# A change to a kernel

A Trainium2 kernel in raw Bass. Each change is traced through the code before it is run; then its result is given, and at the end why.

## The inputs

From the reference program:

~~~python
D_MODEL = 1024
BATCH = 1
SEQ = 256
DEPTH = 2
DEC_BATCH = 8
DEC_SEQ = 8
PAST_LEN = 2048
PAGE_SIZE = 128
MIX_WIDTH = D_MODEL
A_WIDTH = MIX_WIDTH // 2
B_WIDTH = MIX_WIDTH - A_WIDTH
CHUNK_A = 128
A_HEADS = 4
A_HEAD_DIM = A_WIDTH // A_HEADS
B_EXPAND = 128
B_HEADS = B_WIDTH // B_EXPAND
B_DK = B_EXPAND
B_DV = B_WIDTH // B_HEADS
B_QK = B_HEADS * B_DK
CHUNK_B = 64
IN_COLS = 2 * A_WIDTH + 2 * B_QK + 2 * B_WIDTH
SPLITS = [A_WIDTH, 2 * A_WIDTH, 2 * A_WIDTH + B_QK, 2 * A_WIDTH + 2 * B_QK, 2 * A_WIDTH + 2 * B_QK + B_WIDTH]
D_FF = 2816
N_EXPERTS = 8
TOP_K = 2
N_DENSE = (DEPTH + 1) // 2
N_MOE = DEPTH // 2
ALPHA = (2.0 * DEPTH) ** 0.25
BETA = (8.0 * DEPTH) ** -0.25
LN_EPS = 1e-5
RMS_EPS = 1e-6
kernel_name = "hymba_gmlp_hgrn2_deepnorm_adaln_moe_step"
_drawn_inputs = setup_inputs
def setup_inputs(seed: int = 0) -> dict:
    key = jax.random.key(seed)
    ks = jax.random.split(key, 32)
    def nrm(k, shape, scale):
        return jax.random.normal(k, shape, jnp.float32) * scale
    d = D_MODEL
    gate_offset = jnp.concatenate([jnp.zeros((2 * d,), jnp.float32), jnp.ones((d,), jnp.float32),
                                   jnp.zeros((2 * d,), jnp.float32), jnp.ones((d,), jnp.float32)])
    return {
        'x_prompt': nrm(ks[0], (BATCH, SEQ, d), 1.0),
        'x_sample': nrm(ks[1], (DEC_BATCH, DEC_SEQ, d), 1.0),
        'state_hgrn': nrm(ks[2], (DEPTH, DEC_BATCH, B_HEADS, B_DK, B_DV), 0.5),
        'c_prompt': nrm(ks[3], (BATCH, d), 1.0),
        'c_sample': nrm(ks[4], (DEC_BATCH, d), 1.0),
        'w_ada': nrm(ks[5], (DEPTH, d, 6 * d), 0.2 * d ** -0.5),
        'b_ada': nrm(ks[6], (DEPTH, 6 * d), 0.02) + gate_offset,
        'w_in': nrm(ks[7], (DEPTH, d, IN_COLS), d ** -0.5),
        'w_out': nrm(ks[8], (DEPTH, MIX_WIDTH, d), BETA * MIX_WIDTH ** -0.5),
        'a_ln_w': 1.0 + nrm(ks[9], (DEPTH, A_WIDTH), 0.02),
        'a_ln_b': nrm(ks[10], (DEPTH, A_WIDTH), 0.02),
        'a_ws': nrm(ks[11], (DEPTH, A_HEADS, CHUNK_A, CHUNK_A), CHUNK_A ** -0.5),
        'a_bs': 1.0 + nrm(ks[12], (DEPTH, A_HEADS, CHUNK_A), 0.02),
        'lb_logits': nrm(ks[13], (DEPTH, B_QK), 0.5),
        'b_norm_w': 1.0 + nrm(ks[14], (DEPTH, B_DV), 0.02),
        'ln1_w': 1.0 + nrm(ks[15], (DEPTH, d), 0.02),
        'ln1_b': nrm(ks[16], (DEPTH, d), 0.02),
        'ln2_w': 1.0 + nrm(ks[17], (DEPTH, d), 0.02),
        'ln2_b': nrm(ks[18], (DEPTH, d), 0.02),
        'w_ff_gate': nrm(ks[19], (N_DENSE, d, D_FF), d ** -0.5),
        'w_ff_up': nrm(ks[20], (N_DENSE, d, D_FF), d ** -0.5),
        'w_ff_down': nrm(ks[21], (N_DENSE, D_FF, d), BETA * D_FF ** -0.5),
        'w_router': nrm(ks[22], (N_MOE, d, N_EXPERTS), d ** -0.5),
        'e_gate': nrm(ks[23], (N_MOE, N_EXPERTS, d, D_FF), d ** -0.5),
        'e_up': nrm(ks[24], (N_MOE, N_EXPERTS, d, D_FF), d ** -0.5),
        'e_down': nrm(ks[25], (N_MOE, N_EXPERTS, D_FF, d), BETA * D_FF ** -0.5),
    }
def setup_inputs(seed=0):
    import zlib
    import numpy as np
    out = dict(_drawn_inputs(seed))
    spreads = {}
    factors = {'a_ln_w': 8.018, 'a_ln_b': 8.204, 'a_bs': 4.836, 'b_norm_w': 6.038}
    for name, (base, spread) in spreads.items():
        noise = np.random.default_rng([zlib.crc32(name.encode()), seed]).standard_normal(out[name].shape)
        drawn = base * np.exp(spread * noise) if base else spread * noise
        out[name] = __import__('jax').numpy.asarray(drawn.astype(out[name].dtype))
    for name, factor in factors.items():
        out[name] = (out[name] * factor).astype(out[name].dtype)
    return out
~~~

## The kernel

This version passes the check below. Parts that the changes do not touch are left out, as marked.

~~~python
from contextlib import ExitStack
import concourse.bass as bass
from concourse import mybir
ALU = mybir.AluOpType
ACT = mybir.ActivationFunctionType
AX = mybir.AxisListType
F32 = mybir.dt.float32
F32R = mybir.dt.float32r
I32 = mybir.dt.int32
P = 128
class Signal:
    def __init__(self, sem, per=1, base=0):
        self.sem, self.per, self.base = sem, per, base
    def at(self, turn, i=0):
        return turn * self.per + (self.base + i + 1)
def hybrid_trunk(nc, x_prompt, x_sample, state_hgrn, c_prompt, c_sample, w_ada, b_ada, w_in, w_out,
# ... lines 17 to 19 left out
    D = x_prompt.shape[2]
# ... lines 21 to 36 left out
    VTILES = [(0, 0, P), (1, P, P), (2, TP, TS)]
# ... lines 38 to 40 left out
    CW = 256
    SLOT = KD * CW
    NFC = DFF // CW
    LEVELS = [64, 32, 16, 8, 4, 2, 1]
    NL = len(LEVELS) + 1
    assert TP == 2 * P and D == NFC * 0 + KD * P and DEPTH == 2 and DFF % CW == 0 and DS == 8
    WIN_ORDER = [6, 7, 4, 5, 8, 9, 2, 3, 0, 1, 10, 11]
    ADA_A = 2 * KD * P // CW
    NADA = 6 * D // CW
    NWIN = len(WIN_ORDER)
    NWO = D // CW
    RAW, SPL = 4, 3
    FFN_ORDER = [("gate", 0), ("up", 0)]
    for c in range(1, NFC):
        FFN_ORDER += [("gate", c), ("up", c), ("down", c - 1)]
# ... lines 56 to 58 left out
    parts = [w // CW for _, w in EB]
    MOE_ORDER = []
    for e in range(NE):
        for b in range(NEB):
            MOE_ORDER += [(e, "gate", b, i) for i in range(parts[b])]
# ... lines 64 to 72 left out
    MOE_AT = {key: i for i, key in enumerate(MOE_ORDER)}
    NR = len(MOE_ORDER)
    split_keys = [("win", 0, c) for c in WIN_ORDER] + [("wout", 0, c) for c in range(NWO)]
    split_keys += [(k, 0, c) for k, c in FFN_ORDER]
    split_keys += [("win", 1, c) for c in WIN_ORDER] + [("wout", 1, c) for c in range(NWO)]
    split_index = {key: i for i, key in enumerate(split_keys)}
    NSPLIT = len(split_keys)
# ... lines 80 to 114 stand in the diff
            return c.enter_context(nc.sbuf_tensor(name, shape, dt))
        def signal(name, per=1, base=0):
            return Signal(ctx.enter_context(nc.semaphore(name)), per, base)
        raw = sb("raw_ring", [P, RAW, SLOT])
        w_hi = sb("w_hi", [P, SPL, SLOT], F32R)
        w_lo = sb("w_lo", [P, SPL, SLOT], F32R)
        xT = sb("xT", [P, KD, T])
        ident = sb("ident", [P, P])
# ... lines 123 to 138 left out
        wide = sb("wide", [P, 2 * CW])
        nmean = wide[:, 0:T]
# ... lines 141 to 157 left out
            S = sb("S", [P, H, T], c=c1)
# ... lines 159 to 178 left out
        with ExitStack() as c2:
            accT = sb("accT", [P, KD, T], c=c2)
# ... lines 181 to 198 left out
            before = sb("before", [P, P], c=c2)
# ... lines 200 to 222 left out
        bank = [ctx.enter_context(nc.psum_tensor(f"bank{i}", [P, 512], F32)) for i in range(8)]
# ... lines 224 to 226 left out
        prep_in = signal("prep_in")
# ... lines 228 to 233 left out
        raw_in = [signal(f"raw_in{i}") for i in range(RAW + 2)]
        hi_ready = signal("hi_ready")
        lo_ready = signal("lo_ready")
        ada_used = signal("ada_used")
        ada_row = signal("ada_row")
        ada_T = signal("ada_T")
        ada_sum = signal("ada_sum")
# ... lines 241 to 305 left out
        var_ready = signal("var_ready", 2)
# ... lines 307 to 364 left out
        def chunk_source(kind, l, c):
            if kind == "ada":
                return tiled(w_ada[l])[:, c % 2 * KD // 2:(c % 2 + 1) * KD // 2, c // 2 * 2 * CW:(c // 2 + 1) * 2 * CW]
            if kind == "win":
                return tiled(w_in[l])[:, :, c * CW:(c + 1) * CW]
            if kind == "wout":
                return tiled(w_out[l])[:, :, c * CW:(c + 1) * CW]
            if kind == "gate":
                return tiled(w_ff_gate[0])[:, :, c * CW:(c + 1) * CW]
            if kind == "up":
                return tiled(w_ff_up[0])[:, :, c * CW:(c + 1) * CW]
            return tiled(w_ff_down[0])[:, 2 * c:2 * c + 2, :]
        def slot_as(slot, kind):
            if kind == "down":
                return slot.rearrange("p (j n) -> p j n", n=D)
            return slot.rearrange("p (k n) -> p k n", n=2 * CW if kind == "ada" else CW)
        def expert_source(e, kind, b, i):
# ... lines 382 to 385 left out
            return tiled((e_gate if kind == "gate" else e_up)[0, e])[:, k0:k0 + nk, c0:c0 + w]
# ... lines 387 to 389 left out
        def moe_raw(i):
            return (MOE_RAW0 + i) % RAW
        def raw_slot(s):
            if s < RAW:
                return raw[:, s, :]
            return st[:].rearrange("p a b v -> p (a b v)") if s == RAW else kdsp[:]
        @block.sync
        def _(sp):
            def load(key, s, old):
                if old and old[0] == "ada":
                    sp.wait_ge(ada_used.sem, old[1] + 1)
                elif old:
                    sp.wait_ge(lo_ready.sem, old[1] + 1)
                what = ("ada",) + divmod(key[1], NADA) if key[0] == "ada" else split_keys[key[1]]
# ... lines 404 to 406 left out
            for n in range(4):
                load(*loads[n])
# ... lines 409 to 416 left out
            for n in range(4, len(loads)):
                load(*loads[n])
# ... lines 419 to 423 left out
            def experts(rd):
                for i in range(RAW, NR + RAW):
                    expert_load(i % NR, rd * NR + (NSPLIT + i - RAW + 1))
            for i in range(RAW):
                expert_load(i, NSPLIT + i - RAW + 1)
# ... lines 429 to 432 left out
            for n, (half, t) in enumerate((half, t) for half in range(2) for t in range(NT)):
                t0, nt = TILES[t]
                cols = slice(D // 2 * half, D // 2 * (half + 1))
                if n < RAW:
                    sp.wait_ge(raw_in[n].sem, rounds * (16 * NR // RAW) + 16 * (RAW_USES[n] + 1))
# ... lines 438 to 442 left out
        def _(pool):
# ... lines 444 to 448 left out
            link(pool.memset(ident[:], 0.0))
            link(pool.affine_select(out=ident[:], in_=ident[:], compare_op=ALU.not_equal, fill=1.0, base=0,
# ... lines 451 to 468 left out
            link(pool.tensor_copy(rep8[:].rearrange("p (b s) -> p b s", s=DS),
                                  ident[0:DS, 0:DS].unsqueeze(1).to_broadcast([DS, NB, DS])))
# ... lines 471 to 492 left out
            for l in range(DEPTH):
# ... lines 494 to 502 left out
                    pool.dma_start(states[h], state_hgrn[l, :, h].rearrange("b d v -> d b v")).then_inc(st_in[h].sem, 16)
                if l:
                    state_in(0)
                    state_in(1)
                pool.memset(S[:], 0.0).then_inc(consts.sem, 1)
                pool.wait_ge(ws_read.sem, ws_read.at(l, 0))
# ... lines 509 to 515 stand in the diff
                pool.dma_start(chunkv_prompt[l, 0], vtok[:, 1, :]).then_inc(cv_out.sem, 16)
                pool.dma_start(chunkv_sample[l].rearrange("b s a -> (b s) a"), vtok[0:TS, 2, :]).then_inc(cv_out.sem, 16)
                pool.wait_ge(lvl_done.sem, lvl_done.at(l, NL - 2))
                state_in(2)
                pool.wait_ge(qk_ready.sem, qk_ready.at(l))
                state_in(3)
                pool.wait_ge(sp_ready.sem, sp_ready.at(l, 1))
# ... lines 523 to 554 left out
        def loaded(eng, key):
            s, value = landed[key]
            eng.wait_ge(raw_in[s].sem, value)
            return raw_slot(s)
        def chunk_end(key):
            kind, l, c = key
            if kind == "win":
                w = WIN_ORDER.index(c)
                tiles = sum(NT if WIN_ORDER[v] // 2 in (1, 4) else 2 for v in range(w + 1))
                return proj.sem, proj.at(l, tiles - 1)
            if kind == "wout":
                return wo_mm.sem, wo_mm.at(l, 2 * c + 1)
            if kind == "gate":
                return g_mm.sem, g_mm.at(c, 1)
            if kind == "up":
                return u_mm.sem, u_mm.at(c, 1)
# ... lines 571 to 577 stand in the diff
            return (0, 7, 3, 4)[f] if p == 0 else 0
        sel, comb, posm = lg[:, 3], lg[:, 5], lg[:, 6]
        TOP_K = 2
        MW = P + 2 * NE
        NROWS = 7 * DEPTH + 1
        def sum_banks(i):
            return (bank[1], bank[2]) if i else (bank[7], bank[6])
        @block.tensor
        def _(pe):
# ... lines 587 to 593 left out
                return pe.matmul(out, wl, xh, start=False, stop=stop)
            adas = [0]
            def ada(i):
                w = slot_as(loaded(pe, ("ada", i)), "ada")
                p, half = divmod(i, 2)
                before_it = [j for j in range(p) if ada_bank(j) == ada_bank(p)]
                if half == 0 and before_it:
# ... lines 601 to 606 stand in the diff
                                     start=(half == 0), stop=(half == 1))
                last.then_inc(ada_used.sem, 1)
                if half == 0 and p - adas[0] == 1:
                    ada_turn()
            def ada_turn():
# ... lines 612 to 618 stand in the diff
                for i in group_ada.get((w, m), []) if l == 0 else []:
                    ada(i)
            def split_chunk(key):
                i = split_index[key]
                pe.wait_ge(lo_ready.sem, i + 1)
                return [slot_as(b[:, i % SPL, :], key[0]) for b in (w_hi, w_lo)]
            n_proj = [0]
# ... lines 626 to 628 left out
            def win_first(l):
                parts_ = [(split_chunk(("win", l, WIN_ORDER[w])), w, m) for w in range(2) for m in range(2)]
                for kk in range(KD):
                    if kk % 2 == 0:
                        pe.wait_ge(h_lo.sem, h_lo.at(l, kk // 2))
                    for (wh, wl), w, m in parts_:
                        cols = slice(m * P, (m + 1) * P)
                        last = split_mm(bank[1 + 2 * w + m][:, 0:T], act_hi[:, kk, :], act_lo[:, kk, :],
                                        wh[:, kk, cols], wl[:, kk, cols], kk == 0, kk == KD - 1)
                        if kk == KD - 1:
# ... lines 639 to 644 stand in the diff
                tok = WIN_ORDER[w] // 2 in (1, 4)
                for m in range(NT if tok else 2):
                    pe.wait_ge(proj_read.sem, n_proj[0] - 1)
                    b = proj_bank(n_proj[0])
                    for kk in range(KD):
                        if tok:
                            t0, n = TILES[m]
                            last = split_mm(b[0:n, 0:CW], act_hi[:, kk, t0:t0 + n], act_lo[:, kk, t0:t0 + n],
# ... lines 653 to 660 left out
                    if (l, w, m) == (0, NWIN - 1, 0):
                        ada_turn()
# ... lines 663 to 687 left out
            def turn_x(n):
# ... lines 689 to 693 left out
                for kk in range(4):
                    f0 = (4 * (n % 2) + kk) * P
                    last = pe.transpose(bank[1 + n % 2][:, kk * nt:(kk + 1) * nt], xtok[0:nt, t, f0:f0 + P],
                                        ident[0:nt, 0:nt])
# ... lines 698 to 700 left out
            for kk in range(KD):
                last = pe.transpose(bank[3][:, kk * NC:(kk + 1) * NC], crow[:, kk * P:(kk + 1) * P], ident[0:NC, 0:NC])
            last.then_inc(first_T.sem, 1)
            pe.wait_ge(first_read.sem, 1)
            for i in range(ADA_A):
                ada(i)
# ... lines 707 to 709 left out
                if i == 5:
                    pe.wait_ge(rows_in.sem, 16 * NROWS)
                    for l in range(DEPTH):
                        last = pe.transpose(bank[4][:, l * NV:(l + 1) * NV], vrow[:, l, :], ident[0:NV, 0:NV])
                    last.then_inc(first_T.sem, 1)
            ada_turn()
            for l in range(DEPTH):
                for w in range(NWIN):
                    if w == 0:
                        win_first(l)
                    elif w > 1:
# ... lines 721 to 726 stand in the diff
                    if w == 4:
                        pe.wait_ge(ws_masked.sem, l + 1)
                        for h in range(H):
                            last = pe.matmul(bank[7][0:TS, h * TS:(h + 1) * TS], rep8[:],
                                             wsT[0:DS, h, 0:DS].unsqueeze(1).to_broadcast([DS, NB, DS]),
                                             start=True, stop=True)
                        last.then_inc(ws_T.sem, 1)
                    if w > NWIN - NL:
                        level(l, w - (NWIN - NL) - 1)
# ... lines 736 to 749 left out
                for t, t0, n in VTILES:
                    for h in range(H):
                        last = pe.transpose(bank[3 + t][0:n, h * P:(h + 1) * P], k[:, h, t0:t0 + n], ident[:])
# ... lines 753 to 794 left out
                def turn_back(t):
                    _, t0, n = VTILES[t]
                    pe.wait_ge(on_ready.sem, on_ready.at(l, t))
                    for h in range(H):
                        last = pe.transpose(bank[(1, 2, 5)[t]][:, h * n:(h + 1) * n], vtok[0:n, t, h * P:(h + 1) * P],
                                            ident[0:n, 0:n])
# ... lines 801 to 827 left out
                    half_out(j, 0)
                    half_out(j, 1)
                    sums(l, 0, j - 2)
                    if j in (2, 4, 6):
                        pe.wait_ge(st_new.sem, st_new.at(l, j // 2 - 1))
                        new_states(j // 2, bank[3:5])
# ... lines 834 to 839 stand in the diff
                        if kk % 2 == 0:
                            pe.wait_ge(h_lo.sem, h_lo.at(0, 4 + kk // 2))
                        for n, ((wh, wl), b, done) in enumerate(first):
                            cols = slice(n % 2 * P, (n % 2 + 1) * P)
                            last = split_mm(bank[b][:, 0:T], act_hi[:, kk, :], act_lo[:, kk, :], wh[:, kk, cols], wl[:, kk, cols],
# ... lines 845 to 850 stand in the diff
                            pe.wait_ge(a_lo.sem, a_lo.at(c))
                            for m in range(KD):
                                i = KD * c + m
                                if KD * (NFC - 2) <= i - 3:
                                    pe.wait_ge(d_read.sem, i - 2 - KD * (NFC - 2))
                                elif i >= 3:
# ... lines 857 to 867 left out
                        done, read, b0 = (g_mm, g_read, 1) if kind == "gate" else (u_mm, a_ready, 3)
                        for m in range(2):
                            pe.wait_ge(read.sem, read.at(c - 1, m))
                            for kk in range(KD):
                                last = split_mm(bank[b0 + m][:, 0:T], act_hi[:, kk, :], act_lo[:, kk, :],
                                                wh[:, kk, m * P:(m + 1) * P], wl[:, kk, m * P:(m + 1) * P],
                                                kk == 0, kk == KD - 1)
# ... lines 875 to 880 stand in the diff
                if i >= 4:
                    pe.wait_ge(h2_lo.sem, i - 3)
                for kk in range(4):
                    for r0, r1, t0 in rows_of[t]:
                        last = pe.matmul(bank[1 + i % 4][r0:r1, kk * P:(kk + 1) * P], hf[:, 4 * half + kk, t0:t0 + r1 - r0],
                                         ident[:], start=True, stop=True)
# ... lines 887 to 897 left out
            for t in range(NT):
                for r0, r1, t0 in rows_of[t]:
                    last = pe.matmul(bank[5][r0:r1, 384 + t * NE:384 + (t + 1) * NE], lgT[:, t0:t0 + r1 - r0], ident[0:NE, 0:NE],
                                     start=True, stop=True)
            last.then_inc(rt_T.sem, 1)
            def places():
                pe.wait_ge(sel_ready.sem, 1)
                pe.wait_ge(order_ready.sem, 1)
                for t, t0, n in VTILES:
                    for u in range(t):
                        pe.matmul(bank[6][:, t * NE:(t + 1) * NE], ones[:], sel[:, u, :], start=(u == 0), stop=False)
                    for r0, r1, _ in rows_of[t]:
# ... lines 910 to 939 left out
            def slots(rd, e, kind, b, part):
                i = MOE_AT[e, kind, b, part]
                pe.wait_ge(lo_ready.sem, rd * NR + (NSPLIT + i + 1))
                return [expert_slot(a, (NSPLIT + i) % SPL, kind, b) for a in (w_hi, w_lo)]
            def gate_up(rd, e, kind, b, part):
                n = NEB * e + b
                wh, wl = slots(rd, e, kind, b, part)
                if part == 0 and n >= 2:
                    if kind == "gate":
# ... lines 949 to 951 left out
                if (kind, b, part) == ("gate", 0, 0) and e % 2 == 0:
                    pe.wait_ge(xg_lo_ready.sem, xg_lo_ready.at(rd, NF * (e // 2) + NF - 1))
                out = bank[(1 if kind == "gate" else 3) + b % 2][:, 0:EB[b][1]]
# ... lines 955 to 961 left out
            def turn(rd, e, b):
# ... lines 963 to 966 left out
                for j in range(EB[b][1] // P):
                    last = pe.transpose(bank[7][:, j * P:(j + 1) * P], aa2[:, b % 2, j * P:(j + 1) * P], ident[:])
# ... lines 969 to 1006 left out
            def experts(rd):
# ... lines 1008 to 1011 left out
                for e in range(NE):
                    more = e < NE - 2
                    gate_up(rd, e, "gate", 0, 0)
                    if e:
                        turn(rd, e - 1, NEB - 1)
                    gate_up(rd, e, "gate", 0, 1)
# ... lines 1018 to 1024 left out
                    for b in range(1, NEB):
                        if b > 1:
                            turn(rd, e, b - 1)
                        gate_up(rd, e, "gate", b, 0)
# ... lines 1029 to 1034 left out
                        if parts[b] == 2:
                            gate_up(rd, e, "gate", b, 1)
# ... lines 1037 to 1064 left out
            def turn_out(m, t):
                _, t0, n = VTILES[t]
                half, kk = divmod(m, 4)
                last = pe.transpose(bank[OUT_BANK[NT * half + t]][0:n, kk * P:(kk + 1) * P], xT[:, m, t0:t0 + n], ident[:])
# ... lines 1069 to 1078 left out
        def _(act):
# ... lines 1080 to 1085 left out
            def make_hi(upto):
                while done[0] <= min(upto, NSPLIT - 1):
# ... lines 1088 to 1090 left out
                        act.wait_ge(*chunk_end(split_keys[i - SPL]))
                    act.activation(w_hi[:, i % SPL, :], slot, ACT.Copy).then_inc(hi_ready.sem, 1)
                    done[0] += 1
            def ada_rows(i):
                p, half = divmod(i, 2)
                if half == 0:
                    return
# ... lines 1098 to 1104 stand in the diff
                    act.activation(lnx[:, 2, :], sum_banks(i)[0][:, 0:T], ACT.Copy, scale=1.0 / P).then_inc(sh_ready.sem, 1)
                    act.activation(warm[:], eps[:, 0:1], ACT.Sqrt)
                act.wait_ge(dev_ready.sem, dev_ready.at(l, KD * i + m))
                if m >= 2:
                    act.wait_ge(sq_used.sem, sq_used.at(l, KD * i + m - 2))
                act.activation(lnx[:, m % 2, :], xT[:, m, :], ACT.Square).then_inc(sq_ready.sem, 1)
            def deviation(l, i):
                act.wait_ge(sum_mm.sem, sum_mm.at(l, i))
                a = sum_banks(i)[0][:, 0:T]
                act.activation(lnx[:, 3, :], a, ACT.Copy, scale=1.0 / D).then_inc(md_ready.sem, 1)
                act.activation(lnx[:, 2, :], a, ACT.Square, scale=1.0 / D).then_inc(msq_ready.sem, 1)
                act.wait_ge(var_ready.sem, var_ready.at(l, i))
                act.activation(nmean[:], nmean[:], ACT.Sqrt, bias=eps[:, 0:1]).then_inc(sd_ready.sem, 1)
            def tokens_high(i):
                half, t = H2[i]
                act.wait_ge(h2_T.sem, i + 1)
                act.activation(tok_hi[:, t, 512 * half:512 * half + 512], bank[1 + i % 4][:, :], ACT.Copy).then_inc(h2_hi.sem, 1)
            def modulated(l, i, out):
                sh, sc = 3 * KD * i, 3 * KD * i + KD
                for a in range(4):
# ... lines 1125 to 1137 left out
                    if (l, i) != (DEPTH - 1, 1):
# ... lines 1139 to 1141 left out
                        act.activation(act_hi[:, ks, :], out[:, ks, :], ACT.Copy).then_inc(h_hi.sem, 1)
# ... lines 1143 to 1146 left out
            def expert_hi(rd, first, upto):
                for i in range(first, min(upto, NR - 1) + 1):
                    s = moe_raw(i)
                    act.wait_ge(raw_in[s].sem, rd * (16 * NR // RAW) + 16 * (RAW_USES[s] + i // RAW + 1))
                    if i >= SPL:
                        act.wait_ge(w_used.sem, w_used.at(rd, i - SPL))
                    act.activation(w_hi[:, (NSPLIT + i) % SPL, :], raw[:, s, :], ACT.Copy).then_inc(hi_ready.sem, 1)
            act.wait_ge(crow_in.sem, 16 * 2)
            act.activation(crow[:], crow[:], ACT.Silu).then_inc(crow_silu.sem, 1)
            for i in range(6):
                ada_rows(i)
            act.wait_ge(vec_ready.sem, 1)
            act.activation(lt[:, 2:4, :], lt[:, 0:2, :], ACT.Exp).then_inc(lt_exp.sem, 1)
            ada_rows(6)
            ada_rows(7)
            make_hi(0)
# ... lines 1163 to 1168 stand in the diff
                    what, half = WIN_ORDER[w] // 2, WIN_ORDER[w] % 2
                    for i in [j for kk in range(KD) for j in group_ada.get((0, kk), [])] if (l, w) == (0, 0) else []:
                        ada_rows(i)
                    for m in range(NT if what in (1, 4) else 2):
                        act.wait_ge(proj.sem, evs[0] + 1)
                        b = bank[1 + evs[0] % NEV if evs[0] % NEV < 4 else 1 + evs[0] % 2]
                        evs[0] += 1
                        if what in (1, 4):
                            t0, n = TILES[m]
                            dst = (vtok if what == 1 else itok)[0:n, m, half * CW:(half + 1) * CW]
                            src, func = b[0:n, 0:CW], ACT.Gelu if what == 1 else ACT.Copy
# ... lines 1180 to 1185 left out
                        for i in group_ada.get((w, m), []) if l == 0 and w > 1 else []:
                            ada_rows(i)
                    if w == 1:
                        for i in group_ada[1, 0] if l == 0 else []:
                            ada_rows(i)
                    if w == 2:
                        act.wait_ge(ws_T.sem, ws_T.at(l, 0))
                        act.activation(wsT[:].rearrange("p h t -> p (h t)"), bank[7][:, :], ACT.Copy).then_inc(ws_read.sem, 1)
# ... lines 1194 to 1209 left out
                for t, t0, n in VTILES:
                    act.wait_ge(kd_T.sem, kd_T.at(l, t))
                    act.activation(kd[0:n, t, :], bank[3 + t][0:n, :], ACT.Copy).then_inc(kd_ready.sem, 1)
                act.wait_ge(sp_mm.sem, sp_mm.at(l, 0))
                act.activation(kdsp[:, NT * AW:SLOT], bank[6][:, :], ACT.Copy).then_inc(sp_ready.sem, 1)
                act.wait_ge(mx_read.sem, mx_read.at(l, 2))
                act.activation(act_hi[:, 0:H, :], ug[:, 0:H, :], ACT.Copy).then_inc(mix_hi.sem, 1)
                base = split_index[("wout", l, 0)]
# ... lines 1218 to 1226 left out
                def mixed(t):
                    _, t0, n = VTILES[t]
                    act.wait_ge(ob_ready.sem, ob_ready.at(l, t))
                    act.activation(act_hi[:, H:2 * H, t0:t0 + n], ug[:, H:2 * H, t0:t0 + n], ACT.Copy).then_inc(mix_hi.sem, 1)
# ... lines 1231 to 1241 left out
                for h in range(H):
                    act.wait_ge(qs_mm.sem, qs_mm.at(l, h))
                    for b in range(NB):
                        c0 = TP + (b + 1) * DS - 1
                        last = act.activation(states[h][:, b, :], states[h][:, b, :], ACT.Copy, scale=fe[:, h, c0:c0 + 1])
                    last.then_inc(st_kept.sem, 1)
                for j in range(KD):
                    make_hi(base + j // 2 + 2)
                    if j >= 2:
                        squares(l, 0, j - 2)
# ... lines 1252 to 1259 stand in the diff
                        for m in range(2):
                            act.wait_ge(g_mm.sem, g_mm.at(c, m))
                            if c:
                                act.wait_ge(a_ready.sem, a_ready.at(c - 1, m))
                            act.activation(sil[:, m * T:(m + 1) * T], bank[1 + m][:, 0:T], ACT.Silu).then_inc(g_read.sem, 1)
                        make_hi(at[("up", c + 1)] if c < NFC - 1 else at[("down", c)])
                        act.wait_ge(a_ready.sem, a_ready.at(c, 1))
                        if c > 1:
                            act.wait_ge(d_mm.sem, d_mm.at(c - 2, KD - 1))
                        act.activation(dT_hi[c % 2].rearrange("p j t -> p (j t)"), aa[:, :], ACT.Copy).then_inc(a_hi.sem, 1)
                        make_hi(at[("down", c)])
                    make_hi(at[("down", NFC - 1)] + 2)
# ... lines 1272 to 1277 stand in the diff
            act.activation(spread[:, 0:2, 0:P], ident[:].unsqueeze(1).to_broadcast([P, 2, P]), ACT.Copy)
            act.activation(spread[0:TS, 2, P - TS:P], ident[0:TS, 0:TS], ACT.Copy).then_inc(spread_ready.sem, 1)
            tokens_high(3)
            act.wait_ge(rt_sub.sem, 1)
            act.activation(lg[:, 1], lg[:, 1], ACT.Exp).then_inc(rt_exp.sem, 1)
            tokens_high(4)
            tokens_high(5)
            def gathered(rd, p, f):
                act.wait_ge(gx_mm.sem, gx_mm.at(rd, NF * p + f))
                act.activation(xg_hi[p % 2][:, 2 * f:2 * f + 2, :].rearrange("p k s -> p (k s)"),
                               bank[gather_bank(p, f)][:, :], ACT.Copy).then_inc(xg_hi_ready.sem, 1)
# ... lines 1289 to 1297 left out
            def turned(rd, e, b):
# ... lines 1299 to 1303 left out
                act.activation(aT_hi[:].rearrange("p j s -> p (j s)")[:, 0:w], bank[7][:, 0:w], ACT.Copy).then_inc(ea_hi.sem, 1)
            def weighted(rd, e):
# ... lines 1306 to 1308 left out
                for half in range(2):
                    act.activation(y_hi[:, 512 * half:512 * half + 512], bank[5 + half][:, :], ACT.Copy,
                                   scale=wslot[:, e:e + 1]).then_inc(yw_hi.sem, 1)
            def experts(rd):
# ... lines 1313 to 1319 left out
                for e in range(NE):
                    more = e < NE - 2
                    used(rd, e, "gate", 0, 0)
                    used(rd, e, "gate", 0, 1)
# ... lines 1324 to 1333 left out
                    for b in range(1, NEB):
                        if b > 1:
                            turned(rd, e, b - 1)
                        used(rd, e, "gate", b, 0)
# ... lines 1338 to 1341 left out
                        if parts[b] == 2:
                            used(rd, e, "gate", b, 1)
# ... lines 1344 to 1347 left out
                        if b == 2:
# ... lines 1349 to 1351 left out
                            act.activation(GT[:, 0:TP].rearrange("p (t n) -> p t n", n=P),
                                           bank[0][:, 0:2 * MW].rearrange("p (t n) -> p t n", n=MW)[:, :, 0:P], ACT.Copy)
                            act.activation(GT[:, TP:T], bank[0][:, 2 * MW + P - TS:2 * MW + P], ACT.Copy).then_inc(GT_read.sem, 1)
# ... lines 1355 to 1370 left out
            for n in POOL_OUT:
# ... lines 1372 to 1375 left out
                act.activation(xtok[0:nt, t, cols], xtok[0:nt, t, cols], ACT.Copy, scale=fmv[0:nt, t, 3:4]).then_inc(f_by_rs.sem, 1)
        @block.vector
        def _(dve):
# ... lines 1379 to 1384 left out
            def make_lo(upto):
                while done[0] <= min(upto, NSPLIT - 1):
                    i = done[0]
                    dve.wait_ge(hi_ready.sem, i + 1)
                    dve.tensor_tensor(w_lo[:, i % SPL, :], raw_slot(landed["w", i][0]),
                                      w_hi[:, i % SPL, :].bitcast(F32), ALU.subtract).then_inc(lo_ready.sem, 1)
                    done[0] += 1
            def expert_lo(rd, first, upto):
                for i in range(first, min(upto, NR - 1) + 1):
                    s, r = moe_raw(i), (NSPLIT + i) % SPL
                    dve.wait_ge(hi_ready.sem, rd * NR + (NSPLIT + i + 1))
# ... lines 1396 to 1411 left out
            def deviation(l, i):
# ... lines 1413 to 1415 left out
                dve.scalar_tensor_tensor(nmean[:], sum_banks(i)[1][:, 0:T], 1.0 / D, lnx[:, 2, :], ALU.mult,
                                         ALU.subtract).then_inc(var_ready.sem, 1)
# ... lines 1418 to 1426 left out
            def modulate(l, i, out):
# ... lines 1428 to 1454 left out
                    return
                src, w0 = (l, 0) if i else (l - 1, 2 * KD)
                for kk in range(KD):
                    last = dve.tensor_scalar(xT[:, kk, :], xT[:, kk, :], lnA[:, src, w0 + kk:w0 + kk + 1],
                                             lnA[:, src, w0 + KD + kk:w0 + KD + kk + 1], ALU.mult, ALU.add)
                last.then_inc(x_ready.sem, 1)
# ... lines 1461 to 1467 stand in the diff
                ins = dve.tensor_scalar(modT[:, sc:sc + KD, :], modT[:, sc:sc + KD, :], 1.0, None, ALU.add)
                if (l, part) != (0, 0):
                    link(ins)
                    src, w0 = (l, V_LN1W) if part else (l - 1, V_LN2W)
                    w, b = (vecT[:, src, w0 + KD * j:w0 + KD * (j + 1)].unsqueeze(2).to_broadcast([P, KD, NC]) for j in range(2))
                    scale, shift = modT[:, sc:sc + KD, :], modT[:, sc - KD:sc, :]
# ... lines 1474 to 1485 left out
            def ada_sums(p):
                c = p % (NADA // 2)
                dve.wait_ge(ada_T.sem, p + 1)
                dve.tensor_reduce(bank[0][:, 4 * NC * c:4 * NC * (c + 1)].rearrange("p (m c) -> p m c", c=NC),
                                  bank[ada_bank(p)][:, :].rearrange("p (m g c) -> p m c g", m=4, g=4)[:, :, 0:NC, :],
                                  AX.X, ALU.add).then_inc(ada_sum.sem, 1)
            def ada_turned(l, w):
                groups = [(w, m) for m in range(KD)] if l == 0 else []
# ... lines 1494 to 1500 stand in the diff
            for i, (t, half) in enumerate((t, half) for t in range(NT) for half in range(2)):
                t0, n = TILES[t]
                dve.wait_ge(first_T.sem, i + 2)
                dve.tensor_copy(xT[:, 4 * half:4 * half + 4, t0:t0 + n],
                                bank[1 + i % 2][:, 0:4 * n].rearrange("p (k t) -> p k t", t=n)).then_inc(first_read.sem, 1)
                if i == 1:
                    ada_sums(1)
# ... lines 1508 to 1524 left out
            for l in range(DEPTH):
                if l == 0:
                    ada_sums(2)
                    ada_sums(3)
                    modulation(0, 0)
                modulate(l, 0, hmix)
                base = split_index[("win", l, WIN_ORDER[0])]
                def take(i):
# ... lines 1533 to 1536 left out
                    for t, t0, n in VTILES[:3 if small else 2]:
                        mask = (ident[0:n, 0:n] if i == NL - 1 else lvl_mask[0:n, i, 0:n]).bitcast(I32)
                        last = dve.copy_predicated(S[0:n, :, t0:t0 + n], mask.unsqueeze(1).to_broadcast([n, H, n]),
                                                   bank[3 + t][0:n, :].rearrange("p (h t) -> p h t", h=H)[:, :, 0:n])
                    last.then_inc(P_read.sem, 1)
                for w in range(NWIN):
                    make_lo(min(base + w + 2, base + NWIN - 1))
# ... lines 1544 to 1549 stand in the diff
                        for h in range(H):
                            last = dve.tensor_scalar(fe[:, h, :], fe[:, h, :], lbv[:, l, 1, h:h + 1], lbv[:, l, 0, h:h + 1],
                                                     ALU.mult, ALU.add)
                        link(last)
                        dve.tensor_scalar(k[:], fe[:], -1.0, 1.0, ALU.mult, ALU.add).then_inc(fg_ready.sem, 1)
                    if w == 3:
                        dve.wait_ge(lf_ready.sem, lf_ready.at(l))
# ... lines 1557 to 1657 left out
                def gate_b(t):
                    _, t0, n = VTILES[t]
# ... lines 1660 to 1663 left out
                def low_b(t):
                    _, t0, n = VTILES[t]
# ... lines 1666 to 1676 left out
                base = split_index[("wout", l, 0)]
# ... lines 1678 to 1722 left out
                if l == 0:
                    at = {key: split_index[(key[0], 0, key[1])] for key in FFN_ORDER}
                    def gather_down(c):
                        for m in range(KD):
                            i = KD * c + m
                            dve.wait_ge(d_mm.sem, i + 1)
                            if c < NFC - 2:
                                if c:
                                    dve.wait_ge(d_added.sem, d_added.at(c - 1, m))
                                    ins = dve.tensor_tensor(accT[:, m, :], accT[:, m, :], bank[5 + i % 3][:, 0:T], ALU.add)
                                else:
                                    ins = dve.tensor_copy(accT[:, m, :], bank[5 + i % 3][:, 0:T])
# ... lines 1735 to 1744 left out
                    def flush():
                        for m in range(KD):
                            dve.wait_ge(d_added.sem, d_added.at(NFC - 3, m))
                            dve.scalar_tensor_tensor(xT[:, m, 0:TP], accT[:, m, 0:TP], modT[:, 5 * KD + m, 0:1], xT[:, m, 0:TP],
                                                     ALU.mult, ALU.add)
                        link(dve.tensor_tensor(samples(accT[:, :, TP:T]), samples(accT[:, :, TP:T]), per_seq(5 * KD), ALU.mult))
                        link(dve.tensor_tensor(xT[:, :, TP:T], xT[:, :, TP:T], accT[:, :, TP:T], ALU.add))
# ... lines 1752 to 1758 left out
                                              ALU.mult).then_inc(a_ready.sem, 1)
                    def low_part(c):
                        dve.wait_ge(a_hi.sem, a_hi.at(c))
                        dve.tensor_tensor(dT_lo[c % 2].rearrange("p j t -> p (j t)"), aa[:, :],
                                          dT_hi[c % 2].rearrange("p j t -> p (j t)").bitcast(F32), ALU.subtract).then_inc(a_lo.sem, 1)
                    make_lo(at[("gate", 1)])
                    for c in range(NFC - 1):
# ... lines 1766 to 1771 stand in the diff
                        if c < NFC - 2:
                            make_lo(at[("gate", c + 2)])
                    flush()
                    make_lo(at[("down", NFC - 1)])
                    product(NFC - 1)
                    low_part(NFC - 1)
# ... lines 1778 to 1866 left out
            def scattered(rd, e, m):
# ... lines 1868 to 1871 left out
                elif e:
                    dve.wait_ge(sc_read.sem, sc_read.at(rd, KD * (e - 1) + m))
                    dve.tensor_tensor(accT[:, m, :], accT[:, m, :], b[:, 0:T], ALU.add).then_inc(sc_read.sem, 1)
                else:
                    dve.tensor_copy(accT[:, m, :], b[:, 0:T]).then_inc(sc_read.sem, 1)
            def flush_prompt(rd, ms):
                dve.wait_ge(x_ready.sem, x_ready.at(DEPTH - 1, 0))
                dve.wait_ge(sc_read.sem, sc_read.at(rd, KD * (NE - 2) + KD - 1))
                for m in ms:
                    dve.scalar_tensor_tensor(xT[:, m, 0:TP], accT[:, m, 0:TP], modT[:, 5 * KD + m, 0:1], xT[:, m, 0:TP],
                                             ALU.mult, ALU.add)
            def flush_samples(rd):
                dve.tensor_tensor(samples(accT[:, :, TP:T]), samples(accT[:, :, TP:T]), per_seq(5 * KD),
                                  ALU.mult).then_inc(flushed.sem, 1)
                dve.wait_ge(flushed.sem, flushed.at(rd, 0))
                dve.tensor_tensor(xT[:, :, TP:T], xT[:, :, TP:T], accT[:, :, TP:T], ALU.add).then_inc(flushed.sem, 1)
                dve.wait_ge(flushed.sem, flushed.at(rd, 1))
            def experts(rd):
# ... lines 1890 to 1894 left out
                for e in range(NE):
                    more = e < NE - 2
                    used(rd, e, "gate", 0, 0)
                    used(rd, e, "gate", 0, 1)
# ... lines 1899 to 1910 left out
                    for b in range(1, NEB):
# ... lines 1912 to 1915 left out
                        used(rd, e, "gate", b, 0)
# ... lines 1917 to 1922 left out
                        if parts[b] == 2:
                            used(rd, e, "gate", b, 1)
# ... lines 1925 to 2018 left out
~~~

## The check

Each version is built for the chip and then run in the instruction-level simulator with its race detector on. The run must end, and the outputs must be finite and agree with the reference within bounds. A version can fail by a data race, a semaphore race, a deadlock, NaN or inf, wrong values, a read of memory that it has not written, or a refusal by the build. The simulator fills memory that was never written with NaN and refuses most reads of bytes that still belong to an earlier tile. The race detector takes semaphore waits and drains, with what follows from them, as order. Queue order serves between TensorE's matmuls and transposes, except in the row-tile case below; on another engine it does not order a compute instruction's write after an earlier compute instruction's read, whatever the distance. It also counts as data races, when nothing orders them, two engines on one PSUM bank and 32-partition quadrant, reads included; two matmuls from different row tiles of one tiling mode into one bank and quadrant; and two Pool instructions in which different Q7 cores both read or both write the same 16 partitions, the cores being counted from each operand's start partition. A wait on an engine's compute instruction covers its earlier compute instructions. Most reads of SBUF or PSUM bytes last written under another tensor's name are refused, padding included.

## Change 1, to the kernel above

~~~diff
--- before.py
+++ after.py
@@ -80,35 +80,44 @@
     NALL = DEPTH * NADA
     GROUPS = {(0, 1): 1, (0, 3): 1, (0, 5): 1, (1, 0): 1}
     for w in range(2, NWIN - 1):
-        if WIN_ORDER[w] // 2 in (1, 4):
-            GROUPS.update({(w, 0): 1, (w, 1): 1, (w, 2): 2})
+        tok = WIN_ORDER[w] // 2 in (1, 4)
+        if w < 5:
+            GROUPS.update({(w, 0): 1, (w, 1): 1, (w, 2): 2} if tok else {(w, 0): 2, (w, 1): 2})
         else:
-            GROUPS.update({(w, 0): 2, (w, 1): 2})
-    PER = 4
+            GROUPS.update({(w, 0): 1, (w, 2 if tok else 1): 1})
+    LATE = 6
+    NEARLY = NALL - 2 * LATE
     group_ada, n = {}, ADA_A
     for key, cnt_ in GROUPS.items():
         group_ada[key] = list(range(n, n + cnt_))
         n += cnt_
-    assert n == NALL
-    def weight_slot(i):
-        return i % 2 if i < NWIN else (i - NWIN) % RAW
+    assert n == NEARLY
     order = [("ada", i) for i in range(8)] + [("w", 0), ("w", 1), ("ada", 8)]
     order += [("w", 2), ("ada", 9), ("w", 3), ("ada", 10), ("ada", 11)]
-    for w in range(NWIN - 4):
-        a = PER * (w + 3)
-        order += [("ada", a), ("ada", a + 1), ("w", w + 4), ("ada", a + 2), ("ada", a + 3)]
-    a = PER * (NWIN - 4 + 3)
-    order += [("ada", i) for i in range(a, NALL)] + [("w", i) for i in range(NWIN, NSPLIT)]
+    a = ADA_A + 4
+    for w in range(NWIN - 2):
+        n = sum(c for (v, _), c in GROUPS.items() if v == w + 2)
+        order += [("ada", i) for i in range(a, a + n // 2)] + ([("w", w + 4)] if w + 4 < NWIN else [])
+        order += [("ada", i) for i in range(a + n // 2, a + n)]
+        a += n
+    late = {split_index["gate", 0, 1]: NEARLY, split_index["win", 1, WIN_ORDER[2]]: NEARLY + LATE}
+    for i in range(NWIN, NSPLIT):
+        order += [("ada", late[i] + j) for j in range(LATE)] if i in late else []
+        order += [("w", i)]
     assert sorted(i for k, i in order if k == "ada") == list(range(NALL))
-    loads, landed, times, holds = [], {}, [0] * (RAW + 2), [None] * (RAW + 2)
+    assert sorted(i for k, i in order if k == "w") == list(range(NSPLIT))
+    loads, landed, times, holds, ring = [], {}, [0] * (RAW + 2), [None] * (RAW + 2), 0
     for key in order:
-        s = weight_slot(key[1]) if key[0] == "w" else 2 + key[1] % 4
+        if key[1] < (NWIN if key[0] == "w" else NEARLY):
+            s = key[1] % 2 if key[0] == "w" else 2 + key[1] % 4
+        else:
+            s, ring = ring % RAW, ring + 1
         loads.append((key, s, holds[s]))
         times[s] += 1
         holds[s] = key
         landed[key] = (s, 16 * times[s])
     RAW_USES = times[:RAW]
-    MOE_RAW0 = NSPLIT - NWIN
+    MOE_RAW0 = ring
     assert NR % SPL == 0 and NR % RAW == 0 and all(w % CW == 0 for _, w in EB)
     with ExitStack() as ctx:
         def sb(name, shape, dt=F32, c=ctx):
@@ -509,7 +518,7 @@
                 pool.affine_select(out=wsT[:], in_=wsT[:], compare_op=ALU.is_ge, fill=0.0, base=0,
                                    pattern=[[0, H], [1, P]], channel_multiplier=-1).then_inc(ws_masked.sem, 1)
                 if l == 0:
-                    pool.wait_ge(ada_used.sem, NALL)
+                    pool.wait_ge(ada_used.sem, NEARLY)
                     state_in(0)
                     state_in(1)
                 pool.wait_ge(vn_ready.sem, vn_ready.at(l))
@@ -571,7 +580,11 @@
             return d_mm.sem, d_mm.at(c, KD - 1)
         FREE_7 = group_ada[5, 2][0] // 2
         def ada_bank(p):
+            if p >= NEARLY // 2:
+                return (5, 6, 7)[p % 3]
             return (6, 5 if ADA_A // 2 <= p < FREE_7 else 7)[p % 2]
+        def ada_wide(p):
+            return wide[:] if p < NEARLY // 2 else accT[:].rearrange("p k t -> p (k t)")[:, 0:2 * CW]
         def scatter_bank(e, m):
             return (5, 7, 3, 4, 6)[m % 5] if e == NE - 1 else 0
         def gather_bank(p, f):
@@ -601,6 +614,8 @@
                     pe.wait_ge(ada_sum.sem, before_it[-1] + 1)
                 if half == 0 and p == FREE_7 + 1 - FREE_7 % 2:
                     pe.wait_ge(ws_read.sem, ws_read.at(0, 1))
+                if half == 0 and p == NEARLY // 2 + 1:
+                    pe.wait_ge(var_ready.sem, var_ready.at(0, 0))
                 b = bank[ada_bank(p)]
                 for g in range(4):
                     last = pe.matmul(b[32 * g:32 * g + 32, :], cT[:, 4 * half + g, :], w[:, g, :],
@@ -612,7 +627,7 @@
                 p = adas[0]
                 pe.wait_ge(ada_row.sem, p + 1)
                 for m in range(4):
-                    last = pe.transpose(bank[ada_bank(p)][:, m * P:(m + 1) * P], wide[:, m * P:(m + 1) * P], ident[:])
+                    last = pe.transpose(bank[ada_bank(p)][:, m * P:(m + 1) * P], ada_wide(p)[:, m * P:(m + 1) * P], ident[:])
                 last.then_inc(ada_T.sem, 1)
                 adas[0] += 1
             def ada_group(l, w, m):
@@ -639,6 +654,8 @@
                             last.then_inc(proj.sem, 1)
                     ada_group(l, 0, kk)
                 ada_group(l, 1, 0)
+                if l:
+                    ada_turn()
                 n_proj[0] += 4
             def win(l, w):
                 wh, wl = split_chunk(("win", l, WIN_ORDER[w]))
@@ -721,6 +738,8 @@
                         win(l, w)
                     if w == 2:
                         pe.wait_ge(prep_in.sem, 16 * 4 * (l + 1))
+                        if l:
+                            pe.wait_ge(ada_sum.sem, NALL // 2)
                         for h in range(H):
                             last = pe.transpose(bank[7][:, h * P:(h + 1) * P], ws[:, h, :], ident[:])
                         last.then_inc(ws_T.sem, 1)
@@ -834,6 +853,8 @@
                 sums(l, 0, KD - 2)
                 sums(l, 0, KD - 1)
                 if l == 0:
+                    for i in range(NEARLY, NEARLY + LATE):
+                        ada(i)
                     first = [(split_chunk((kind, 0, 0)), b0 + m, done) for kind, b0, done in (("gate", 1, g_mm), ("up", 3, u_mm))
                              for m in range(2)]
                     for kk in range(KD):
@@ -845,6 +866,7 @@
                                             kk == 0, kk == KD - 1)
                             if kk == KD - 1:
                                 last.then_inc(done.sem, 1)
+                    ada_turn()
                     for kind, c in FFN_ORDER[2:]:
                         wh, wl = split_chunk((kind, 0, c))
                         if kind == "down":
@@ -875,6 +897,8 @@
                             last.then_inc(done.sem, 1)
                     for m in range(KD - 4, KD):
                         sums(l, 1, m)
+                    for i in range(NEARLY + LATE, NALL):
+                        ada(i)
             rows_of = [[(0, P, 0)], [(0, P, P)], [(0, TS, TP), (TS, P, TP)]]
             def turn_tokens(i):
                 half, t = H2[i]
@@ -1098,7 +1122,7 @@
                 act.wait_ge(ada_used.sem, i + 1)
                 if p:
                     act.wait_ge(ada_T.sem, p)
-                act.activation(wide[:], bank[ada_bank(p)][:, :], ACT.Copy).then_inc(ada_row.sem, 1)
+                act.activation(ada_wide(p), bank[ada_bank(p)][:, :], ACT.Copy).then_inc(ada_row.sem, 1)
             def squares(l, i, m):
                 if m == 0:
                     act.wait_ge(sh_mm.sem, sh_mm.at(l, i))
@@ -1163,6 +1187,9 @@
             evs = [0]
             for l in range(DEPTH):
                 modulated(l, 0, hmix)
+                if l:
+                    ada_rows(NALL - 2)
+                    ada_rows(NALL - 1)
                 base = split_index[("win", l, WIN_ORDER[0])]
                 for w in range(NWIN):
                     make_hi(min(base + w + 2, base + NWIN - 1))
@@ -1252,8 +1279,13 @@
                 squares(l, 0, KD - 2)
                 squares(l, 0, KD - 1)
                 deviation(l, 0)
+                if l == 0:
+                    for i in range(NEARLY, NEARLY + 4):
+                        ada_rows(i)
                 modulated(l, 1, hf)
                 if l == 0:
+                    for i in range(NEARLY + 4, NEARLY + LATE):
+                        ada_rows(i)
                     at = {key: split_index[(key[0], 0, key[1])] for key in FFN_ORDER}
                     make_hi(at[("gate", 1)])
                     for c in range(NFC):
@@ -1272,6 +1304,8 @@
                     for m in range(KD):
                         squares(l, 1, m)
                     deviation(l, 1)
+                    for i in range(NEARLY + LATE, NALL - 2):
+                        ada_rows(i)
             act.wait_ge(rt_mm.sem, 1)
             act.activation(lgT[:], bank[5][0:NE, 0:T], ACT.Copy).then_inc(rt_row.sem, 1)
             tokens_high(2)
@@ -1461,7 +1495,7 @@
                 dve.wait_ge(x_ready.sem, x_ready.at(src, 1 - i))
             def modulation(l, part):
                 a, b = (0, 2 * KD) if part == 0 else (2 * KD, NM)
-                dve.wait_ge(ada_sum.sem, NALL // 2 if l else b * P // (2 * CW))
+                dve.wait_ge(ada_sum.sem, l * (NADA // 2) + b * P // (2 * CW))
                 bias = vecT[:, l, V_ADA + a:V_ADA + b].unsqueeze(2).to_broadcast([P, b - a, NC])
                 link(dve.tensor_tensor(modT[:, a:b, :], bank[0][:, a * NC:b * NC].rearrange("p (m c) -> p m c", c=NC), bias, ALU.add))
                 sc = 4 * KD if part else KD
@@ -1494,7 +1528,7 @@
                 for p in [i // 2 - 1 for g in groups for i in group_ada.get(g, []) if i % 2 == 0 and i > ADA_A]:
                     ada_sums(p)
                 if (l, w) == (0, NWIN - 1):
-                    ada_sums(NALL // 2 - 1)
+                    ada_sums(NEARLY // 2 - 1)
             dve.wait_ge(first_T.sem, 1)
             dve.tensor_copy(cT[:, :, 0:NC], bank[3][:, 0:KD * NC].rearrange("p (k c) -> p k c", c=NC)).then_inc(first_read.sem, 1)
             ada_sums(0)
@@ -1544,6 +1578,8 @@
                     if w == 0 and l == 0:
                         link(dve.tensor_scalar(xT[:], xT[:], ALPHA, None, ALU.mult))
                     if w == 1 and l:
+                        for p in range((NEARLY + LATE) // 2, NALL // 2):
+                            ada_sums(p)
                         modulation(l, 1)
                     if w == 2:
                         dve.wait_ge(proj_read.sem, proj_read.at(l, 3))
@@ -1766,6 +1802,8 @@
                         if c:
                             gather_down(c - 1)
                         product(c)
+                        for p in range(NEARLY // 2, (NEARLY + LATE) // 2) if c == 0 else []:
+                            ada_sums(p)
                         make_lo(at[("up", c + 1)])
                         low_part(c)
                         make_lo(at[("down", c)])
~~~

### Trace

1. Inventory of the hunks, in order.
 - Schedule: the early groups shrink. `LATE = 6` and `NEARLY = NALL - 2 * LATE` appear, `order` gains two late batches, slots after the early part go round a `ring`, and `MOE_RAW0 = ring`.
 - Pool waits `ada_used` for `NEARLY`.
 - `ada_bank` gives 5, 6, 7 for late pairs. `ada_wide` gives the first 512 columns of `accT` for late pairs.
 - PE: a `var_ready` wait, transposes from `ada_wide`, `ada_turn()` at the end of the layer 1 `win_first`, an `ada_sum` wait before the `ws` transposes, two late batches, and one turn after the first gate/up.
 - ACT: `ada_rows` at three late places.
 - DVE: a new count in `modulation`, `ada_sums(NEARLY // 2 - 1)` in `ada_turned`, `ada_sums` of the late pairs at c == 0 and at layer 1, w == 1.

2. Counts. NADA = 24, NALL = 48, ADA_A = 8, NEARLY = 36. The token windows are w = 4..7. Groups: 4 for w 0 and 1, 12 for w 2..4, 2 each for w 5..10, which is 12. So n = 8 + 28 = 36, and `assert n == NEARLY` holds. The load loop gives 12..23 in fours for w = 0..2, then 24/25, 26/27 up to 34/35; w = 9 adds none. The late lists give 36..41 and 42..47. Both sorted assertions hold, if the hidden line closes FFN_ORDER with the last down.

3. Early pairs. `group_ada[5, 2]` is [25], so FREE_7 = 12, and `FREE_7 + 1 - FREE_7 % 2` is 13, an odd pair in bank 7. Pair 13 begins at (6, 0), behind the `ws_read.at(0, 1)` wait. Pair 17 ends at (10, 1), is turned at (0, NWIN - 1, 0), and is summed by `ada_sums(NEARLY // 2 - 1)`. These agree.

4. Ring. NSPLIT = 12 + 4 + 33 + 12 + 4 = 65. Items 12..17 take ring 0..5, ada 36..41 take 6..11 (slots 2, 3, 0, 1, 2, 3), item 18 takes slot 0. Ada 42..47 take ring 45..50. The end is ring 65. The last four occupants are items 61..64, which matches `NSPLIT + i - RAW + 1`. 65 % 4 = 1 equals the old 53 % 4.

5. Does batch 1 deadlock? Ada 38 needs slot 0 from item 16, so `lo_ready` 17; ada 39 needs item 17. ACT makes both highs at `make_hi(base + j // 2 + 2)`, j = 4 and j = 6, where base + 5 = 17. The matching DVE `make_lo` is in left-out lines. If DVE reaches it before `modulate(0, 1)`, nothing cycles. `ada_rows(37)` needs turn 17; `ada(38)` turns 18 after row 19 of the count; `ada_rows(39)` needs turn 18; `ada(40)` turns 19. Then `modulated` feeds the first gate/up, and the turn of 20 waits for `ada_rows(41)`, which stands after it. No cycle in the printed lines.

6. Banks in batch 1. Pair 18 is in bank 5, whose earlier ada sums are done. Pair 19 is in bank 6, pair 20 in 7, the layer-norm sum banks. `var_ready.at(0, 0)` = 1 follows the DVE read of bank 6, and that read needs `msq_ready`, so both ACT reads of bank 7 are past. The down matmuls reuse 5..7 only after `a_lo.at(0)`, and `low_part(0)` comes after `ada_sums(18..20)` on DVE. Closed. Bank users of `half_out` are left out.

7. Batch 2. PE runs ada 42..47 after the last `sums(l, 1, m)`. Pair 21 in bank 5 follows sums that need the finished `xT`, hence the down reads. Ada 44 and 45 need slots of items 49 and 50, so `lo_ready` 50 and 51. ACT makes those highs at `make_hi(at[("down", NFC - 1)] + 2)`, which is 50. The DVE part is in left-out lines 1778 on; a late `make_lo` would hang here, but nothing printed shows it.

8. `modulation(1, 0)` waits 12 + 16 * 128 / 512 = 16, at most 18, so it is met. `modulation(1, 1)` waits 24, after `ada_sums(21..23)`. DVE reaches w == 1 and needs `ada_T` 24, which PE gives at the end of `win_first(1)`. The turn of 23 needs `ada_rows(47)`, which ACT does right after `modulated(1, 0)`. The later bank 7 transposes wait `ada_sum` 24. Consistent.

9. The staging buffer. `accT` is a tensor of `c2`, and `S` one of `c1`, which is closed before `with ExitStack() as c2`. Their space is therefore shared between phases. `accT` has 8 * 320 = 2560 floats per partition, `S` 4 * 320 = 1280. With `S` first in `c1` and `accT` first in `c2`, the staged 512 columns are `S[:, 0, :]` and 192 columns of `S[:, 1, :]`. The start of `c1` is left out.

10. Question: who writes those bytes near batch 2? At l = 1 Pool runs `state_in(0)`, `state_in(1)`, then `pool.memset(S[:], 0.0)`. In the old code the last use of `accT` in layer 0 was `flush()` on DVE, so Pool needed no later event. Its only changed wait is `ada_used` at `l == 0`. Now ACT writes `accT` for pairs 21 and 22 after `deviation(0, 1)`, and for pair 23 after `modulated(1, 0)`; PE reads it as late as the `ada_turn()` in `win_first(1)`, with `ada_T` reaching 24.

11. Does a printed wait order the memset after `ada_T` 24? Pool's `ws_read.at(l, 0)` wait, which would follow `ada_sum` 24, stands after the memset. Nor does ACT wait for Pool's `consts` before `ada_rows(46)` in the printed lines. Lines 494 to 502 are hidden and untouched. A wait there that frees the layer 0 tensors covers the flush, not a turn which did not exist then. If Pool goes early, the ACT row lands on zeroed `S` with nothing ordering the two. If it goes late, PE reads bytes being cleared. Engines are independent processors unless a semaphore joins them, as the Trainium skill states in its architecture page (Trainium Architecture — The Big Picture).

12. Batch 1 against the same space: `S` was last read in the layer 0 mix before the output projection, and ACT waits `ada_used` from PE after that. DVE writes `accT` at `gather_down(0)` after `ada_sums(20)`. That part is clean.

13. Weighing. Arithmetic, banks and ring close. The fault met first is the layer 1 `memset` of `S` against the late rows staged in `accT`, unordered on the printed lines: a data race, with a refused read under another name behind it. The doubt is the hidden layout and hidden Pool waits; a hang through a late `make_lo` ranks below. The forecast is a data race.

Verdict before the run: it fails with a data race (chance of passing: 33 in 100).

### Result

The version passed the check. It also gave the right result on a Trainium2 chip.

## Why change 1 passed

A near version failed with a data race:

~~~text
PsumBankConflict: PSUM bank conflict (core 0): PE WRITE(bank7) and the earlier DVE READ(bank7) both use PSUM bank 7, partitions 0-31, and nothing orders them: the earlier instruction is DVE instruction #500 and engine PE is only synchronized with DVE instructions through #496.
Prior Instruction I-15786 : DVE TensorReduce wait:S[ada_T]>=24 out=[dt.float32@bank0_set+396:[[512, 128], [1, 36]]] in=[dt.float32@bank7_set:[[512, 128], [128, 4], [1, 9], [32, 4]]] op=AluOpType.add axis=AxisListType.X  update:S[ada_sum]++1
[cut]
~~~

From that version to this one:

~~~diff
--- before.py
+++ after.py
@@ -739,4 +739,6 @@
                     if w == 2:
                         pe.wait_ge(prep_in.sem, 16 * 4 * (l + 1))
+                        if l:
+                            pe.wait_ge(ada_sum.sem, NALL // 2)
                         for h in range(H):
                             last = pe.transpose(bank[7][:, h * P:(h + 1) * P], ws[:, h, :], ident[:])
~~~

The riskiest spot is bank 7 at the start of layer 1. `return (5, 6, 7)[p % 3]` puts late pair 23 there, because 23 % 3 = 2. PE turns it at the end of `win_first(1)`, and DVE reduces it only at w == 1, in `ada_sums`. At w == 2 PE writes `bank[7][:, h * P:(h + 1) * P]` with the `ws` transposes. The `prep_in` wait before them concerns a load. The `lo_ready` wait that `win(1, 2)` makes asks for item `base + 2`, whose low part DVE produces before these sums. Neither covers the reduction.

The added `pe.wait_ge(ada_sum.sem, NALL // 2)` waits for 24 increments. Pair 23's sum is the 24th, so the read is finished before PE writes.

The near version lacks exactly these two lines. Its message names a DVE `TensorReduce` with `S[ada_T]>=24`, reading bank 7 and writing `bank0_set+396`: 4 * 9 * 11 = 396, where 11 = 23 % 12, hence pair 23. The named write is PE's into bank 7. The message as printed here does not show the PE instruction, but the wait that removes the conflict stands directly before the `ws` transposes, the next PE writes into bank 7, so the write is theirs. The PSUM page gives the rule: two engines on one bank and quadrant must be ordered. This version's run was clean, and a chip run gave the right result.

The trace in hindsight. Step 9 went wrong. It reasoned "With `S` first in `c1`" and, from that, put the staged 512 columns in `S`; steps 10 and 11 then treated the overlap as fact, and step 13 forecast a race from it while naming the hidden layout as a doubt. Step 11 also assumed, without a printed line, that a hidden Pool wait could cover only the flush. The printed code gives no addresses. It shows only that `S` belongs to `c1` and that `accT` is the first printed tensor of `c2`. The clean run excludes an unordered overlap, but does not tell whether the bytes are disjoint or a wait orders them.

Before the run, the code would have supported only a possible race.

Step 8 touched the real place with "The later bank 7 transposes wait `ada_sum` 24", but closed it in one clause. It did not say that pair 23 is in bank 7, or that `lo_ready` would not cover the read. Step 7 checked bank 5 alone of the banks of pairs 21 to 23. The late `make_lo` hang it raised is not in this version: the run ended. Step 1 counts three late places for `ada_rows` on ACT; the diff has four, in three hunks. The counts of steps 2 to 4 hold on recount.

To carry over. When staged work is moved into a PSUM bank that another phase also writes, find the last engine that reads the bank and check that a wait or drain, with what follows from it, orders the next writer after that read: for instance a wait on that reader's own semaphore, at its final count, or on a later compute instruction of that engine. Do not rest a race on two tensors sharing bytes unless their printed allocation shows it.
